# A change to a kernel

A Trainium2 kernel in raw Bass. Each change is traced through the code before it is run; then its result is given, and at the end why.

## The inputs

From the reference program:

~~~python
D_MODEL = 1024
BATCH = 1
SEQ = 256
DEPTH = 1
N_META = 16
CONV_CH = D_MODEL
CONV_WIDTH = 31
RET_HEADS = 4
RET_DK = 256
RET_DV = 512
RET_CHUNK = 128
ROPE_BASE = 10000.0
COLS_CONV = 2 * CONV_CH
COLS_Q = RET_HEADS * RET_DK
COLS_K = RET_HEADS * RET_DK
COLS_V = RET_HEADS * RET_DV
COLS_G = RET_HEADS * RET_DV
COLS_GATE = 2 * D_MODEL
PROJ_COLS = COLS_CONV + COLS_Q + COLS_K + COLS_V + COLS_G + COLS_GATE
N_EXPERTS = 32
TOP_K = 4
D_EXPERT = D_MODEL
SWIGLU_LIMIT = 7.0
SWIGLU_ALPHA = 1.702
EXPERT_BLOCK = 128
EPS = 1e-5
kernel_name = "hybrid_conv_retention_moe_block"
_drawn_inputs = setup_inputs
def setup_inputs(seed: int = 0) -> dict:
    key = jax.random.key(seed)
    ks = jax.random.split(key, 24)
    f32 = jnp.float32
    nrm = lambda k, shape, scale: jax.random.normal(k, shape, f32) * scale
    gain = lambda k, shape: 1.0 + 0.02 * jax.random.normal(k, shape, f32)
    return {
        "x": jax.random.normal(ks[0], (BATCH, SEQ, D_MODEL), f32),
        "meta_tokens": nrm(ks[1], (N_META, D_MODEL), 1.0),
        "norm_mix_w": gain(ks[2], (DEPTH, D_MODEL)),
        "w_in": nrm(ks[3], (DEPTH, D_MODEL, PROJ_COLS), D_MODEL ** -0.5),
        "conv_dw_w": nrm(ks[4], (DEPTH, CONV_WIDTH, CONV_CH), CONV_WIDTH ** -0.5),
        "conv_dw_b": nrm(ks[5], (DEPTH, CONV_CH), 0.02),
        "conv_ln_w": gain(ks[6], (DEPTH, CONV_CH)),
        "conv_ln_b": nrm(ks[7], (DEPTH, CONV_CH), 0.02),
        "w_conv_out": nrm(ks[8], (DEPTH, CONV_CH, D_MODEL), CONV_CH ** -0.5),
        "b_conv_out": nrm(ks[9], (DEPTH, D_MODEL), 0.02),
        "ret_gn_w": gain(ks[10], (DEPTH, RET_HEADS * RET_DV)),
        "w_ret_out": nrm(ks[11], (DEPTH, RET_HEADS * RET_DV, D_MODEL), (RET_HEADS * RET_DV) ** -0.5),
        "w_mix_out": nrm(ks[12], (DEPTH, D_MODEL, D_MODEL), D_MODEL ** -0.5),
        "norm_ffn_w": gain(ks[13], (DEPTH, D_MODEL)),
        "w_router": nrm(ks[14], (DEPTH, D_MODEL, N_EXPERTS), D_MODEL ** -0.5),
        "b_router": nrm(ks[15], (DEPTH, N_EXPERTS), 0.01),
        "w_gate_up": nrm(ks[16], (DEPTH, N_EXPERTS, D_MODEL, 2 * D_EXPERT), D_MODEL ** -0.5),
        "b_gate_up": nrm(ks[17], (DEPTH, N_EXPERTS, 2 * D_EXPERT), 0.02),
        "w_down": nrm(ks[18], (DEPTH, N_EXPERTS, D_EXPERT, D_MODEL), D_EXPERT ** -0.5),
        "b_down": nrm(ks[19], (DEPTH, N_EXPERTS, D_MODEL), 0.02),
        "norm_final_w": gain(ks[20], (D_MODEL,)),
    }
def setup_inputs(seed=0):
    import zlib
    import numpy as np
    out = dict(_drawn_inputs(seed))
    spreads = {}
    factors = {'b_gate_up': 5.497, 'b_down': 6.367, 'norm_final_w': 2.958}
    for name, (base, spread) in spreads.items():
        noise = np.random.default_rng([zlib.crc32(name.encode()), seed]).standard_normal(out[name].shape)
        drawn = base * np.exp(spread * noise) if base else spread * noise
        out[name] = __import__('jax').numpy.asarray(drawn.astype(out[name].dtype))
    for name, factor in factors.items():
        out[name] = (out[name] * factor).astype(out[name].dtype)
    return out
~~~

## The kernel

This version passes the check below. Parts that the changes do not touch are left out, as marked.

~~~python
from contextlib import ExitStack
import concourse.bass as bass
from concourse import mybir
F32 = mybir.dt.float32
I32 = mybir.dt.int32
U32 = mybir.dt.uint32
R32 = mybir.dt.float32r
BF16 = mybir.dt.bfloat16
ALU = mybir.AluOpType
ACT = mybir.ActivationFunctionType
AX_X = mybir.AxisListType.X
P = 128
D = 1024
KC = D // P
META = 16
REAL = 256
TT = REAL // P
# ... lines 18 to 23 left out
VC = DV // P
UNIT = 256
HID = 512
NE = 32
TOPK = 4
SLOTS = 64
MAXB = 48
LOADS = 12
AHEAD = 4
PLACES = 16
FIXED = 28
# ... lines 35 to 41 left out
TAP0, LNW, LNB, BCO, GNW, FNW = 0, 256, 264, 272, 280, 296
NPAR = 304
class Chain:
    def __init__(self, eng, sem):
        self.eng, self.sem, self.base, self.n = eng, sem, 0, 0
# ... lines 47 to 49 left out
    def wait(self, back=0):
# ... lines 51 to 57 left out
def build_block(nc, a, out):
    with ExitStack() as ctx:
        def sb(name, shape, dt=F32):
            return ctx.enter_context(nc.sbuf_tensor(name, shape, dt))
        def sem(name):
            return ctx.enter_context(nc.semaphore(name))
        pb = ctx.enter_context(nc.psum_tensor("pb", [P, 8, 512], F32))
        n_parts, n_rt, n_scratch = 2 * KC * TALL, 5 * VC * REAL, 11296
        late_w = sb("late_w", [P, n_parts + n_rt])
        parts = nc.alloc_sbuf_tensor_at("parts", [P, n_parts], R32, offset=nc.sbuf_base - 4 * (n_parts + n_rt))
        rT = late_w[:, n_parts:n_parts + n_rt].rearrange("p (a b) -> p a b", b=REAL)
        ylo = nc.alloc_sbuf_tensor_at("ylo", [P, 5 * VC, REAL], R32, offset=nc.sbuf_base - 4 * n_rt)
        hx = sb("hx", [P, TT, D])
        cv = sb("cv", [P, KC, REAL])
        cvlo = nc.alloc_sbuf_tensor_at("cvlo", [P, KC, REAL], R32, offset=nc.sbuf_base - 4 * KC * REAL)
        ubuf = sb("ubuf", [P, KC * (PADL + TALL)])
        work = sb("work", [P, n_scratch + 6 * KC * UNIT])
# ... lines 75 to 83 left out
        par = sb("par", [P, NPAR])
        ident = sb("ident", [P, P])
        ones = sb("ones", [P, P])
        before = sb("before", [P, P])
        iota_s = sb("iota_s", [P, SLOTS])
        iota_e = sb("iota_e", [P, NE])
        iota_b = sb("iota_b", [P, MAXB])
        mhalf = sb("mhalf", [P, 1])
# ... lines 92 to 98 stand in the diff
        off = sb("off", [P, MAXB])
        hw = sb("hw", [P, TT, D])
        yhi01 = nc.alloc_sbuf_tensor_at("yhi01", [P, 2 * VC, REAL], R32, offset=nc.sbuf_base - 4 * TT * D)
        hot1 = sb("hot1", [P, TT, SLOTS])
        slotc = sb("slotc", [P, TT])
# ... lines 104 to 115 left out
        xT = ubuf[:, 0:512].rearrange("p (k n) -> p k n", k=KC)
# ... lines 117 to 119 left out
        flat = work[:, 0:n_scratch]
        at = [0]
# ... lines 122 to 151 left out
        prow = dflat[:, 5 * D:5 * D + 384].rearrange("p (a b) -> p a b", a=3)
        junk1 = dflat[:, 5 * D + 384:6 * D + 384]
        sq = flat[:, 0:KC * REAL].rearrange("p (a b) -> p a b", a=KC)
        sga = flat[:, n_scratch - 2 * KC * REAL:n_scratch - KC * REAL].rearrange("p (a b) -> p a b", a=KC)
        sgb = flat[:, n_scratch - KC * REAL:n_scratch].rearrange("p (a b) -> p a b", a=KC)
# ... lines 157 to 162 stand in the diff
        sig = flat[0:SLOTS, 1280:1280 + HID]
        gates = flat[:, 1792:1792 + REAL]
        pick = flat[:, 2048:3072]
        act = pick[0:SLOTS, :].rearrange("p (s n) -> p s n", s=2)
        at[0] = 3072
        wr = tmp(KC, NE)
        brb, nblk, pend = tmp(NE), tmp(NE), tmp(NE)
# ... lines 170 to 183 stand in the diff
        cols = sem("cols")
        colse = sem("colse")
        a_full, b_full = sem("a_full"), sem("b_full")
        a_free, b_free = sem("a_free"), sem("b_free")
        sq_done, vr_done, pow_done, xn_done = (sem(n) for n in ("sq_done", "vr_done", "pow_done", "xn_done"))
# ... lines 189 to 203 left out
            sem(n) for n in ("xc_done", "lsq_done", "lnv_done", "lnp_done", "lnd_done", "lnx_done", "ln_done"))
        gb_done, merged = sem("gb_done"), sem("merged")
# ... lines 206 to 213 stand in the diff
        min_rdy, clip_rdy, sig_rdy, prod_rdy, act_rdy = (
            sem(n) for n in ("min_rdy", "clip_rdy", "sig_rdy", "prod_rdy", "act_rdy"))
        turned, at_rdy = sem("turned"), sem("at_rdy")
        down_done, y_rdy, scat_done = sem("down_done"), sem("y_rdy"), sem("scat_done")
# ... lines 218 to 224 stand in the diff
        w_ro = a["w_ret_out"][0].rearrange("(k p) n -> p k n", p=P)
        w_mo = a["w_mix_out"][0].rearrange("(k p) n -> p k n", p=P)
        w_gu, w_dn = a["w_gate_up"], a["w_down"]
        def expert_src(e, of, i):
            if isinstance(e, int):
                return of[e, i, :, :]
            return of[bass.ds(e, 1), i, :, :].rearrange("o p n -> p (o n)")
# ... lines 232 to 245 left out
        def place_at(n, count=1):
            if n < 4:
                return split_w[:, n * 2 * D:(n + count) * 2 * D]
            if n < 8:
                return late_w[:, (n - 4) * 2 * D:(n - 4 + count) * 2 * D]
            first = n_scratch - 4 * D + (n - 8) * 2 * D
            return work[:, first:first + count * 2 * D]
        block = ctx.enter_context(nc.Block())
        @block.sync
        def _(sp):
# ... lines 256 to 262 left out
            def four(i, e):
                b = (i - 1) // 3
# ... lines 265 to 270 stand in the diff
                sp.dma_start(place_at(AHEAD + n, 2), expert_src(e, of, i // 4)[:, i % 4 * 2 * D:(i % 4 + 2) * 2 * D]).then_inc(l_in[n // 2], 16)
            xr = a["x"][0].rearrange("(t p) n -> p t n", p=P)
            for t in range(TT):
                sp.dma_start(hx[:, t, :], xr[:, t, :]).then_inc(x_in[t], 16)
            sp.dma_start(hm[0:META, :], a["meta_tokens"]).then_inc(meta_in, 16)
            sp.dma_start(wmb, a["norm_mix_w"][0:1, :].to_broadcast([P, D])).then_inc(wmb_in, 16)
# ... lines 277 to 300 left out
            for q in range(3):
                sp.dma_start(brows[q * NE:(q + 1) * NE, 0:2 * D], a["b_gate_up"][0]).then_inc(bias_in, 16)
                sp.dma_start(brows[q * NE:(q + 1) * NE, 2 * D:3 * D], a["b_down"][0]).then_inc(bias_in, 16)
            for i in range(UC):
                load(LCONV + i, w_co, i)
            for n in range(UC):
                if n == 2:
                    sp.wait_ge(a_full, CONV0)
                    sp.wait_ge(b_full, CONV0)
                    four(1, 0)
                load(LMIX + n, w_mo, n)
            sp.wait_ge(a_full, 48)
            sp.wait_ge(b_full, 48)
# ... lines 314 to 335 stand in the diff
            rounds = sp.value_load(nblocks[0:1, 0:1], min_val=NE - 1 - FIXED, max_val=MAXB - 2 - FIXED)
            last = sp.value_load(nblocks[0:1, 1:2], min_val=NE - 1, max_val=MAXB - 2)
            def reload(b, n, e, of, j):
                sp.wait_ge(w_used, LOADS * b + (FIXED * LOADS - 2 * AHEAD + n + 2))
                later_pair(n, e, of, j)
            with sp.Fori(0, rounds) as b:
# ... lines 342 to 346 left out
                reload(b, 6, e1, w_gu, 2)
                reload(b, 8, e0, w_dn, 0)
                reload(b, 10, e0, w_dn, 2)
            el = sp.value_load(table[0:1, bass.ds(last + 1, 1)], min_val=0, max_val=NE - 1)
# ... lines 351 to 357 stand in the diff
                sp.dma_start(outr[:, t, :], osb[:, t, :]).then_inc(out_in, 16)
            sp.wait_ge(out_in, 16 * TT)
        @block.gpsimd
        def _(pool):
            pool.memset(ident[:, :], 0.0).then_inc(consts, 1)
            pool.memset(ones[:, :], 1.0).then_inc(consts, 1)
# ... lines 364 to 379 left out
            pool.memset(stat[:, 18:20], 0.0).then_inc(rope_done, 1)
# ... lines 381 to 405 left out
        def _(pe):
            def copyT(o, i, n):
                return pe.transpose(o, i, ident[0:n, 0:n])
            def keep_busy(n, bank):
                for _ in range(n):
                    pe.matmul(pb[:, bank, 0:P], ident[:, :], ident[:, :], start=True, stop=True, skip_group_check=True)
# ... lines 412 to 426 left out
            def split_project(n, odd, fill, bank, t0, free, full):
                pe.wait_ge(free, 2 * fill)
                for c in range(2):
                    pe.wait_ge(m_lo, n + c)
                    x = 2 * odd + c
                    for j in range(2):
                        for k in range(KC // 2):
                            wh, wl = (w[:, x, k * UNIT + j * P:k * UNIT + (j + 1) * P] for w in (whi, wlo))
                            first, last = c == 0 and k == 0, c == 1 and k == KC // 2 - 1
# ... lines 436 to 550 left out
            def turn_h2(t, half):
                pe.wait_ge(h2_done, 2 * t + half + 1)
# ... lines 553 to 555 left out
            def router(t, half):
                pe.wait_ge(x2e, 2 * t + half + 1)
# ... lines 558 to 560 left out
                if half:
                    ins.then_inc(lgt, 1)
            def gather_first(t, bank, half):
                pe.wait_ge(xf_rdy, t + 1)
                pe.wait_ge(hot_rdy, t + 1)
                for k in range(4 * half, 4 * half + 4):
                    ins = pe.matmul(pb[:, bank, k * SLOTS:(k + 1) * SLOTS], hw[:, t, k * P:(k + 1) * P], hot1[:, t, :],
                                    start=True, stop=True)
                return ins
            pe.wait_ge(a_free, 50)
            for t in range(TT):
                if t:
                    pe.wait_ge(b_free, 50)
                for n in range(UC):
                    s, use = place(LMIX + n)
                    pe.wait_ge(landed[s], 16 * use)
                    for k in range(KC):
                        if t == 0 and n == 0 and k in (0, KC - 2):
                            pe.wait_ge(merged, KC if k else KC - 2)
                        if t and n == 3 and k == KC - 2:
                            pe.wait_ge(route, 1)
                            pe.matmul(pb[:, 0, 0:NE], before[:, :], mask[:, 0, :], start=True, stop=True,
                                      skip_group_check=True).then_inc(rank_done, 1)
                        ins = pe.matmul(pb[:, 2 * t + n // 2, n % 2 * UNIT:(n % 2 + 1) * UNIT], yret[:, k, t * P:(t + 1) * P],
                                        ring[:, s, k, :], start=(k == 0), stop=(k == KC - 1))
                    ins.then_inc(mix_done, 1)
# ... lines 587 to 589 left out
                    if t and n == 2:
                        turn_h2(1, 0)
                        pe.wait_ge(wr_rdy, 1)
                        router(0, 0)
                        router(0, 1)
            router(1, 0)
            turn_h2(1, 1)
            gather_first(0, 5, 0)
            router(1, 1)
            gather_first(0, 5, 1).then_inc(first_done, 1)
            pe.matmul(pb[:, 1, 0:NE], ones[:, :], mask[:, 0, :], start=True, stop=False)
# ... lines 601 to 619 stand in the diff
                def at(n):
# ... lines 621 to 637 stand in the diff
                            ins = pe.matmul(pb[u * SLOTS:(u + 1) * SLOTS, bank, :], xT[:, 2 * i + k, :],
                                            w[:, k, u * HID:(u + 1) * HID], start=(i == 0 and k == 0),
                                            stop=False, skip_group_check=True)
                    if i < 3:
                        ins.then_inc(w_used, 1)
                pe.wait_ge(sel_rdy, sel)
                for u in range(2):
                    ins = pe.matmul(pb[u * SLOTS:(u + 1) * SLOTS, bank, :], pick_e[:, :],
                                    bias3[:, u * D + s * HID:u * D + (s + 1) * HID],
                                    start=False, stop=True, skip_group_check=True)
                ins.then_inc(w_used, 1)
# ... lines 649 to 657 left out
            def down(s, at, n0, i):
# ... lines 659 to 664 left out
                ins.then_inc(w_used, 1)
# ... lines 666 to 671 left out
            def turn_gates():
                for t in range(TT):
                    for c in range(2):
# ... lines 675 to 709 stand in the diff
                turn_gates()
                if more:
# ... lines 712 to 717 stand in the diff
                turn_act(1, 2 * b + 2)
                down(0, at, n0, 1)
# ... lines 720 to 740 stand in the diff
            sc.dma_start(prow[:, 0, :], rows[0][0:P, :]).then_inc(par_in, 16)
            sc.dma_start(prow[0:TAPS * KC - P, 1, :], rows[0][P:TAPS * KC, :]).then_inc(par_in, 16)
# ... lines 743 to 747 left out
            for t in range(3):
# ... lines 749 to 755 left out
                sc.activation(junk1[0:rows_, :], hm[0:META, :] if t == 2 else hx[:, t, :], ACT.Square,
                              accum_out=stat[0:rows_, t:t + 1]).then_inc(sq_done, 1)
            def bias_part(rows):
                sc.activation(bias3[rows, :], brows[rows, :], ACT.Copy).then_inc(b3_step, 1)
# ... lines 760 to 857 left out
            for u in range(RET0 + 2, RET0 + 2 * UC):
                if u == RET0 + 4:
                    sc.wait_ge(xc_done, 2)
                    sc.activation(sq, cv[:, :, :], ACT.Square).then_inc(lsq_done, 1)
                for c in range(2):
                    high(u, c)
            for k in range(KC):
                if k % (KC // 2) == 0:
                    sc.wait_ge(lnx_done, 1 + k // (KC // 2))
                sc.activation(cv[:, k, :], cv[:, k, :], ACT.Silu, scale=par[:, LNW + k:LNW + k + 1],
                              bias=par[:, LNB + k:LNB + k + 1]).then_inc(ln_done, 1)
            for c in range(2):
                part = slice(c * KC // 2, (c + 1) * KC // 2)
                sc.wait_ge(ln_done, (c + 1) * KC // 2)
                sc.activation(cvhi[:, part, :], cv[:, part, :], ACT.Copy).then_inc(cvhi_done, 1)
# ... lines 873 to 877 left out
            for i in (1, 2):
                sc.wait_ge(b3_step, 1 + i)
# ... lines 880 to 885 stand in the diff
                sc.wait_ge(x2t, 2 * t + half + 1)
                sc.activation(xn2T[:, 4 * half:4 * half + 4, t * P:(t + 1) * P],
                              pb[:, 4 + 2 * t + half, :].rearrange("p (k n) -> p k n", n=P), ACT.Copy).then_inc(x2e, 1)
# ... lines 889 to 911 stand in the diff
                sc.wait_ge(min_rdy, n + 1)
                sc.activation(sig, hg, ACT.Sigmoid, scale=ALPHA).then_inc(sig_rdy, 1)
            def act_turned(s, n):
                sc.wait_ge(turned, n)
                sc.activation(actT[:, s, :, :], pb[:, 7, 0:4 * SLOTS].rearrange("p (c n) -> p c n", n=SLOTS),
                              ACT.Copy).then_inc(at_rdy, 1)
            def slot_gates(b):
                sc.wait_ge(ght_done, b + 1)
                sc.wait_ge(hotT_rdy, b + 1)
                sc.activation(gates, pb[:, 4, 0:REAL], ACT.Copy, accum_out=gslot).then_inc(gslot_rdy, 1)
            def weigh(b, used):
                sc.wait_ge(w_used, used)
                sc.wait_ge(scat_done, b + 1)
                sc.wait_ge(gslot_rdy, b + 1)
                sc.activation(ysb, pb[:, 6, :], ACT.Copy, scale=gslot).then_inc(y_rdy, 1)
            sigmoid(1)
            with sc.Fori(0, last) as b:
# ... lines 929 to 934 left out
                weigh(b, LOADS * b + 16)
            sigmoid(2 * last + 2)
            slot_gates(last)
# ... lines 938 to 945 stand in the diff
                              accum_out=stat[:, t:t + 1]).then_inc(sq_done, 1)
        @block.vector
        def _(dve):
            def variance(t, rows, n):
                dve.wait_ge(sq_done, n)
                dve.tensor_scalar(stat[0:rows, 3 + t:4 + t], stat[0:rows, t:t + 1], 1.0 / D, EPS, ALU.mult,
                                  ALU.add).then_inc(vr_done, 1)
            dve.memset(bias3[3 * NE:P, :], 0.0).then_inc(zeroed, 1)
            for c in (22, 23):
                dve.memset(stat[:, c:c + 1], 0.0).then_inc(b_free, 1)
# ... lines 956 to 958 left out
            for t in range(3):
                rows = META if t == 2 else P
                dve.wait_ge(pow_done, t + 1)
                dve.scalar_tensor_tensor(out=xn[0:rows, t, :], in0=hm[0:META, :] if t == 2 else hx[:, t, :],
                                         scalar=stat[0:rows, 6 + t:7 + t], in1=wmb[0:rows, :], op0=ALU.mult,
                                         op1=ALU.mult).then_inc(xn_done, 1)
            def low(u, c):
                dve.wait_ge(m_hi, 2 * u + c + 1)
                dve.tensor_tensor(wlo[:, 2 * (u % 2) + c, :], m_raw(u, c), whi[:, 2 * (u % 2) + c, :].bitcast(F32),
                                  ALU.subtract).then_inc(m_lo, 1)
# ... lines 969 to 1075 left out
            def y_low(h):
                dve.wait_ge(yhi_done, h + 1)
                part = slice((h + 1) * VC, (h + 2) * VC)
# ... lines 1079 to 1149 left out
            for c in range(2):
                m = pb[:, 5:6, 0:REAL].to_broadcast([P, KC // 2, REAL])
                part = cv[:, c * KC // 2:(c + 1) * KC // 2, :]
# ... lines 1153 to 1169 left out
            for c in range(2):
                part = cv[:, c * KC // 2:(c + 1) * KC // 2, :]
                dve.tensor_tensor(part, part, pb[:, 4:5, 0:REAL].to_broadcast([P, KC // 2, REAL]), ALU.mult).then_inc(lnx_done, 1)
            for c in range(2):
                part = slice(c * KC // 2, (c + 1) * KC // 2)
                dve.wait_ge(cvhi_done, c + 1)
                dve.tensor_tensor(cvlo[:, part, :], cv[:, part, :], cvhi[:, part, :].bitcast(F32), ALU.subtract).then_inc(cvlo_done, 1)
# ... lines 1177 to 1182 left out
            for i in range(UC):
# ... lines 1184 to 1188 left out
                for j in range(2):
                    c = 2 * i + j
                    dve.wait_ge(full, 2 * (f // 2) + 1 + j)
                    dve.scalar_tensor_tensor(out=sga[:, c, :], in0=pb[:, 2 * (f % 2) + j, 0:REAL], scalar=par[:, BCO + c:BCO + c + 1],
                                             in1=sga[:, c, :], op0=ALU.add, op1=ALU.mult).then_inc(free, 1)
                    dve.wait_ge(free, 2 * (f // 2 + 1) + 1 + j)
                    dve.tensor_tensor(yret[:, c, :], yret[:, c, :], sga[:, c, :], ALU.add).then_inc(merged, 1)
            dve.wait_ge(b3_step, 1)
            dve.tensor_tensor(brows, brows, bias3[0:3 * NE, :], ALU.subtract).then_inc(b3_step, 1)
            dve.wait_ge(b3_step, 4)
            dve.tensor_tensor(brows[2 * NE:3 * NE, :], brows[2 * NE:3 * NE, :], bias3[2 * NE:3 * NE, :],
                              ALU.subtract).then_inc(b3_step, 1)
            def residual(t, half):
# ... lines 1202 to 1210 stand in the diff
            rt = Chain(dve, route_step)
# ... lines 1212 to 1215 left out
            def choose(t):
                dve.wait_ge(lgt, t + 1)
                dve.wait_ge(pow_done, 4 + t)
                dve.scalar_tensor_tensor(out=lg[:, t, :], in0=pb[:, 4 + 2 * t, 0:NE], scalar=stat[:, 6 + t:7 + t],
                                         in1=brb[:, :], op0=ALU.mult, op1=ALU.add).then_inc(lgt_read, 1)
# ... lines 1221 to 1227 left out
                dve.tensor_reduce(mask[:, t, :], hot4[:, t].rearrange("p k e -> p e k"), AX_X, ALU.add).then_inc(route, 1)
                dve.wait_ge(route, t + 1)
            def settle(t):
                dve.wait_ge(rank_done, t + 1)
# ... lines 1232 to 1237 stand in the diff
            do(dve.tensor_copy(tabf[:, 0:NE], iota_b[:, 0:NE]))
            dve.wait_ge(rout_in, 32)
            weigh_router()
            residual(0, 0)
            residual(0, 1)
            variance(0, P, 4)
# ... lines 1244 to 1250 stand in the diff
            dve.wait_ge(half_done, 1)
            dve.wait_ge(sq_done, 6)
            dve.tensor_scalar(stat[:, 4:5], stat[:, 1:2], 1.0 / D, stat[:, 14:15], ALU.mult, ALU.add).then_inc(vr_done, 1)
# ... lines 1254 to 1256 left out
            def further_blocks():
                cnt = pb[:, 0, NE:2 * NE]
                n_more = MAXB - NE
                dve.wait_ge(rank_done, 3)
# ... lines 1261 to 1265 left out
                dve.tensor_scalar(nblocks[:, 1:2], pend[0:1, NE - 1:NE], float(NE - 1), None, ALU.add).then_inc(table_done, 1)
                dve.tensor_scalar(nblocks[:, 0:1], pend[0:1, NE - 1:NE], float(NE - 1 - FIXED), None, ALU.add).then_inc(table_done, 1)
# ... lines 1268 to 1277 left out
                do(dve.tensor_reduce(off[:, NE:MAXB], c3, AX_X, ALU.add))
                do(dve.tensor_tensor(off[:, NE:MAXB], iota_b[:, 0:n_more], off[:, NE:MAXB], ALU.subtract))
                do(dve.tensor_scalar(off[:, NE:MAXB], off[:, NE:MAXB], 1.0, float(SLOTS), ALU.add, ALU.mult))
                do(dve.memset(off[:, 0:NE], 0.0))
# ... lines 1282 to 1290 stand in the diff
            dve.tensor_copy(xT, pb[:, 5, :].rearrange("p (k n) -> p k n", n=SLOTS)).then_inc(half_done, 1)
            dve.wait_ge(half_done, 2)
            for half in range(2):
                if half:
                    dve.wait_ge(gathered, 1)
# ... lines 1296 to 1306 stand in the diff
                do(dve.tensor_scalar(gate4[:, t, :], gate4[:, t, :], stat[:, 12 + t:13 + t], None, ALU.mult))
                do(dve.tensor_tensor(hot4[:, t], hot4[:, t], gate4[:, t, :].rearrange("p (k o) -> p k o", o=1)
                                     .to_broadcast([P, TOPK, NE]), ALU.mult))
                do(dve.tensor_reduce(gdense[:, t, :], hot4[:, t].rearrange("p k e -> p e k"), AX_X, ALU.add))
            dve.wait_ge(table_done, 4)
            last = dve.value_load(nblocks[0:1, 1:2], min_val=NE - 1, max_val=MAXB - 2)
            def gate_rows(n, e):
                first = isinstance(e, int)
                for t in range(TT):
                    dve.tensor_scalar(gatehot[:, t, :], iota_s[:, :], slot[:, t, e:e + 1] if first else slotc[:, t:t + 1],
                                      gdense[:, t, e:e + 1] if first else gdense[:, t, bass.ds(e, 1)],
                                      ALU.is_equal, ALU.mult).then_inc(gh_rdy, 1)
                dve.wait_ge(gh_rdy, 2 * n + 2)
            def next_rows(n, e):
# ... lines 1321 to 1324 left out
                dve.tensor_scalar(slotc[:, :].rearrange("p (t o) -> p t o", o=1), here, ahead, None,
                                  ALU.subtract).then_inc(slot_step, 1)
# ... lines 1327 to 1330 left out
            def activate(s, n, used):
                dve.wait_ge(w_used, used)
# ... lines 1333 to 1338 left out
                dve.tensor_scalar(hu, pb[SLOTS:P, 4 + s, :], -LIMIT, LIMIT, ALU.max, ALU.min).then_inc(clip_rdy, 1)
                dve.wait_ge(sig_rdy, n)
                dve.tensor_tensor(sig, sig, hg, ALU.mult).then_inc(prod_rdy, 1)
                dve.wait_ge(clip_rdy, n + 1)
                dve.wait_ge(prod_rdy, n)
                dve.scalar_tensor_tensor(out=act[:, s, :], in0=hu, scalar=1.0, in1=sig, op0=ALU.add,
                                         op1=ALU.mult).then_inc(act_rdy, 1)
# ... lines 1346 to 1362 left out
            activate(1, 2 * last + 2, LOADS * last + 8)
            slots_hot(last)
            for t in range(TT):
                variance(t, P, 7 + t)
# ... lines 1367 to 1373 stand in the diff
         "b_gate_up", "w_down", "b_down", "norm_final_w"]
# ... lines 1375 to 1404 left out
~~~

## The check

Each version is built for the chip and then run in the instruction-level simulator with its race detector on. The run must end, and the outputs must be finite and agree with the reference within bounds. A version can fail by a data race, a semaphore race, a deadlock, NaN or inf, wrong values, a read of memory that it has not written, or a refusal by the build. The simulator fills memory that was never written with NaN and refuses most reads of bytes that still belong to an earlier tile. The race detector takes semaphore waits and drains, with what follows from them, as order. Queue order serves between TensorE's matmuls and transposes, except in the row-tile case below; on another engine it does not order a compute instruction's write after an earlier compute instruction's read, whatever the distance. It also counts as data races, when nothing orders them, two engines on one PSUM bank and 32-partition quadrant, reads included; two matmuls from different row tiles of one tiling mode into one bank and quadrant; and two Pool instructions in which different Q7 cores both read or both write the same 16 partitions, the cores being counted from each operand's start partition. A wait on an engine's compute instruction covers its earlier compute instructions. Most reads of SBUF or PSUM bytes last written under another tensor's name are refused, padding included.

## Change 1, to the kernel above

~~~diff
--- before.py
+++ after.py
@@ -92,7 +92,7 @@
         epsc = sb("epsc", [P, 1])
         stat = sb("stat", [P, 24])
         topi = sb("topi", [P, TT, 8], U32)
-        onehot = sb("onehot", [P, TT, SLOTS])
+        onehot = sb("onehot", [P, TT, SLOTS], BF16)
         table = sb("table", [1, MAXB + 1], I32)
         nblocks = sb("nblocks", [1, 2], I32)
         tabf = sb("tabf", [P, MAXB])
@@ -157,6 +157,7 @@
         rflat = late_w[:, n_parts:n_parts + n_rt]
         lnd = flat[:, KC * REAL:(KC + 1) * REAL].rearrange("p (t n) -> p t n", t=TT)
         brows = flat[0:3 * NE, 4096:4096 + 3 * D]
+        x3 = flat[:, 4096:4096 + 3 * D].bitcast(BF16).rearrange("p (q a b) -> p q a b", q=3, a=TT)
         gatehot = flat[:, 0:TT * SLOTS].rearrange("p (a b) -> p a b", a=TT)
         hg = flat[0:SLOTS, 256:256 + HID]
         hu = flat[0:SLOTS, 768:768 + HID]
@@ -170,14 +171,16 @@
         lg, mask, gdense, slot = (tmp(TT, NE) for _ in range(4))
         top, topf, gate4 = tmp(TT, 8), tmp(TT, TOPK), tmp(TT, TOPK)
         assert at[0] <= 4096
-        junk2 = rflat[:, 4096:5120]
+        junk2 = flat[:, 4096 + 2 * D:4096 + 3 * D]
+        rest = rflat[:, 4096:5120]
         xn2T = flat[:, 0:KC * REAL].rearrange("p (a b) -> p a b", a=KC)
         osb = rflat[:, KC * REAL:2 * KC * REAL].rearrange("p (a b) -> p a b", a=TT)
-        nwb = cv[:, :, :].rearrange("p a b -> p (a b)").rearrange("p (a b) -> p a b", a=2)
+        nwb = cv[:, :, :].rearrange("p a b -> p (a b)")[:, 0:D]
         x_in, meta_in, wmb_in = [sem(f"x_in{t}") for t in range(TT)], sem("meta_in"), sem("wmb_in")
         eid_in, par_in, bias_in, tab_in, rout_in, nwb_in = (sem(n) for n in ("eid_in", "par_in", "bias_in", "tab_in", "rout_in", "nwb_in"))
         landed = [sem(f"landed{s}") for s in range(6)]
         e_in = [sem(f"e_in{s}") for s in range(PLACES // 4)]
+        end_in = [sem(f"end_in{i}") for i in range(2)]
         l_in = [sem(f"l_in{s}") for s in range(LOADS // 2)]
         consts = sem("consts")
         masked = sem("masked")
@@ -206,8 +209,8 @@
         h2_done, x2t, x2e, lgt, route = sem("h2_done"), sem("x2t"), sem("x2e"), sem("lgt"), sem("route")
         shift_done, route_step = sem("shift_done"), sem("route_step")
         exp_done, rank_done, table_done = sem("exp_done"), sem("rank_done"), sem("table_done")
-        mix_done, hw_done, half_done, xf_rdy, first_done, wr_rdy = (
-            sem(n) for n in ("mix_done", "hw_done", "half_done", "xf_rdy", "first_done", "wr_rdy"))
+        mix_done, xh_rdy, half_done, xf_rdy, first_done, wr_rdy = (
+            sem(n) for n in ("mix_done", "xh_rdy", "half_done", "xf_rdy", "first_done", "wr_rdy"))
         w_used = sem("w_used")
         lgt_read = sem("lgt_read")
         hid_done = sem("hid_done")
@@ -218,7 +221,7 @@
         ght_done, gslot_rdy, hotT_rdy = sem("ght_done"), sem("gslot_rdy"), sem("hotT_rdy")
         hot_rdy, gathered, xt_rdy = sem("hot_rdy"), sem("gathered"), sem("xt_rdy")
         gh_rdy, sel_rdy, sel_used, slot_step = sem("gh_rdy"), sem("sel_rdy"), sem("sel_used"), sem("slot_step")
-        zeroed, b3_step = sem("zeroed"), sem("b3_step")
+        zeroed, b3_step, x3_rdy, xr_rdy = sem("zeroed"), sem("b3_step"), sem("x3_rdy"), sem("xr_rdy")
         acc_done, fin, out_rdy, out_in = sem("acc_done"), sem("fin"), sem("out_rdy"), sem("out_in")
         w_in = a["w_in"][0].rearrange("(k p) n -> p k n", p=P)
         w_co = a["w_conv_out"][0].rearrange("(k p) n -> p k n", p=P)
@@ -265,6 +268,12 @@
                 of, q = ((w_dn, 0), (w_gu, 1), (w_gu, 0))[i % 3] if i else (w_gu, 0)
                 x = e + (b + 1 if i % 3 == 2 else b) if i else 0
                 sp.dma_start(place_at(4 * (i % 4), 4), expert_src(x, of, q)).then_inc(e_in[i % 4], 16)
+            def pair_of_four(i, e, half):
+                b = (i - 1) // 3
+                of, q = ((w_dn, 0), (w_gu, 1), (w_gu, 0))[i % 3]
+                x = e + (b + 1 if i % 3 == 2 else b)
+                sp.dma_start(place_at(4 * (i % 4) + 2 * half, 2),
+                             expert_src(x, of, q)[:, half * 4 * D:(half + 1) * 4 * D]).then_inc(e_in[i % 4], 16)
             def used(i):
                 return 4 * i + 4
             def later_pair(n, e, of, i):
@@ -314,22 +323,26 @@
             four(0, 0)
             sp.dma_start(wr, a["w_router"][0].rearrange("(k p) n -> p k n", p=P)).then_inc(rout_in, 16)
             sp.dma_start(brb, a["b_router"][0:1, :].to_broadcast([P, NE])).then_inc(rout_in, 16)
-            sp.dma_start(nwb[:, 0, :], a["norm_ffn_w"][0:1, :].to_broadcast([P, D])).then_inc(nwb_in, 16)
-            sp.dma_start(nwb[:, 1, :], a["norm_final_w"].rearrange("(o n) -> o n", o=1)[0:1, :]
+            sp.dma_start(nwb, a["norm_final_w"].rearrange("(o n) -> o n", o=1)[0:1, :]
                          .to_broadcast([P, D])).then_inc(nwb_in, 16)
             sp.wait_ge(merged, KC)
             four(2, 0)
-            sp.wait_ge(mix_done, 8)
-            four(3, 0)
+            for half in range(2):
+                sp.wait_ge(mix_done, 6 + 2 * half)
+                pair_of_four(3, 0, half)
             fours = 3 * FIXED + 1
-            trips = (fours - 5) // 12
-            sp.wait_ge(w_used, used(0))
-            four(4, 0)
+            trips = (fours - 8) // 12
+            for i in range(4, 7):
+                for half in range(2):
+                    sp.wait_ge(w_used, used(i - 4) - 2 + 2 * half)
+                    pair_of_four(i, 0, half)
+            sp.wait_ge(w_used, used(3))
+            four(7, 0)
             with sp.Fori(0, trips) as g:
-                for i in range(5, 17):
+                for i in range(8, 20):
                     sp.wait_ge(w_used, 4 * LOADS * g + used(i - 4))
                     four(i, 4 * g)
-            for i in range(5 + 12 * trips, fours):
+            for i in range(8 + 12 * trips, fours):
                 sp.wait_ge(w_used, used(i - 4))
                 four(i, 0)
             sp.wait_ge(table_done, 4)
@@ -351,7 +364,9 @@
             reload(rounds, 0, el, w_gu, 4)
             reload(rounds, 2, el, w_gu, 6)
             reload(rounds, 4, el, w_dn, 0)
-            reload(rounds, 6, el, w_dn, 2)
+            sp.wait_ge(w_used, LOADS * rounds + (FIXED * LOADS - 2 * AHEAD + 6 + 2))
+            for i in range(2):
+                sp.dma_start(place_at(AHEAD + 6 + i), expert_src(el, w_dn, 0)[:, (2 + i) * 2 * D:(3 + i) * 2 * D]).then_inc(end_in[i], 16)
             outr = out[0].rearrange("(t p) n -> p t n", p=P)
             for t in range(TT):
                 sp.wait_ge(out_rdy, t + 1)
@@ -601,19 +616,21 @@
             keep_busy(3, 2)
             pe.wait_ge(route, 2)
             pe.matmul(pb[:, 1, 0:NE], before[:, :], mask[:, 1, :], start=False, stop=True).then_inc(rank_done, 1)
-            keep_busy(2, 2)
+            pe.matmul(pb[:, 0, NE:2 * NE], ones[:, :], mask[:, 0, :], start=True, stop=False, skip_group_check=True)
+            pe.matmul(pb[:, 0, NE:2 * NE], ones[:, :], mask[:, 1, :], start=False, stop=True,
+                      skip_group_check=True).then_inc(rank_done, 1)
             gather_first(1, 3, 0).then_inc(first_done, 1)
             gather_first(1, 7, 1).then_inc(gathered, 1)
             def gather():
                 for k in range(KC):
-                    for t in range(TT):
-                        ins = pe.matmul(pb[:, 7, k * SLOTS:(k + 1) * SLOTS], hw[:, t, k * P:(k + 1) * P], onehot[:, t, :],
-                                        start=(t == 0), stop=(t == TT - 1))
+                    for n in range(3 * TT):
+                        ins = pe.matmul(pb[:, 7, k * SLOTS:(k + 1) * SLOTS], x3[:, n % 3, n // 3, k * P:(k + 1) * P],
+                                        onehot[:, n // 3, :], start=(n == 0), stop=(n == 3 * TT - 1))
                 ins.then_inc(gathered, 1)
             def fixed_unit(g, j):
                 def at(n):
                     i, part = 3 * j + 1 + n // 4, n % 4
-                    pe.wait_ge(e_in[i % 4], 48 * g + 16 * (i // 4 + 1))
+                    pe.wait_ge(e_in[i % 4], 48 * g + (16 if i < 3 else 32 if i == 3 else 16 * (i // 4 + 2)))
                     return place_at(4 * (i % 4) + part)
                 return at
             def later_unit(i):
@@ -621,17 +638,26 @@
                     pe.wait_ge(l_in[n // 2], 16 * i + 16)
                     return place_at(AHEAD + n)
                 return at
+            def last_unit(i):
+                def at(n):
+                    if n < 6:
+                        return later_unit(i)(n)
+                    pe.wait_ge(end_in[n - 6], 16)
+                    return place_at(AHEAD + n)
+                return at
             def first_unit(n):
                 pe.wait_ge(e_in[0], 16)
                 return place_at(n)
-            def hidden(s, at, n0, sel, n=None, tokens=None):
+            def hidden(s, at, n0, sel, n=None, first=False):
                 bank = 4 + s
                 if n is not None:
                     pe.wait_ge(min_rdy, n)
                     pe.wait_ge(clip_rdy, n)
-                if tokens is not None:
-                    pe.wait_ge(xt_rdy, tokens)
                 for i in range(4):
+                    if first and i == 0:
+                        pe.wait_ge(xh_rdy, 1)
+                    if first and i == 2:
+                        pe.wait_ge(xt_rdy, 1)
                     w = at(n0 + i).rearrange("p (k n) -> p k n", k=2)
                     for k in range(2):
                         for u in range(2):
@@ -675,35 +701,36 @@
                         ins = pe.matmul(pb[c * SLOTS:(c + 1) * SLOTS, 4, t * P:(t + 1) * P], gatehot[:, t, :], ident[:, :],
                                         start=True, stop=True, skip_group_check=True)
                 ins.then_inc(ght_done, 1)
-            def scatter(stop):
+            def add_residual():
+                for t in range(TT):
+                    for c in range(2):
+                        pe.matmul(pb[:, 2 * t + c, :], ident[:, :], hx[:, t, c * 512:(c + 1) * 512],
+                                  start=False, stop=False, skip_group_check=True)
+            def scatter(start=False, stop=False):
                 for t in range(TT):
                     for c in range(2):
                         rows = slice(c * SLOTS, (c + 1) * SLOTS)
                         ins = pe.matmul(pb[:, 2 * t + c, :], hotT[rows, t * P:(t + 1) * P], ysb[rows, :],
-                                        start=False, stop=stop, skip_group_check=True)
+                                        start=start, stop=stop, skip_group_check=True)
+                    if stop:
+                        ins.then_inc(acc_done, 1)
                 return ins
             pe.wait_ge(b3_step, 6)
             pe.wait_ge(zeroed, 1)
-            pe.matmul(pb[:, 0, NE:2 * NE], ones[:, :], mask[:, 0, :], start=True, stop=False, skip_group_check=True)
-            pe.matmul(pb[:, 0, NE:2 * NE], ones[:, :], mask[:, 1, :], start=False, stop=True,
-                      skip_group_check=True).then_inc(rank_done, 1)
-            hidden(0, first_unit, 0, 1, tokens=1)
+            hidden(0, first_unit, 0, 1, first=True)
             pe.wait_ge(table_done, 4)
-            pe.wait_ge(h2_done, 4)
-            for t in range(TT):
-                for c in range(2):
-                    pe.matmul(pb[:, 2 * t + c, :], ident[:, :], hx[:, t, c * 512:(c + 1) * 512],
-                              start=True, stop=False, skip_group_check=True)
             rounds = pe.value_load(nblocks[0:1, 0:1], min_val=NE - 1 - FIXED, max_val=MAXB - 2 - FIXED)
             last = pe.value_load(nblocks[0:1, 1:2], min_val=NE - 1, max_val=MAXB - 2)
-            def first_half(b, at, more):
+            def first_half(b, at, more, first=False):
                 hidden(1, at, 0, b + 1, 2 * b + 1)
                 if more:
                     pe.wait_ge(hot_rdy, 2 * b + 4)
+                    if first:
+                        pe.wait_ge(xr_rdy, 4)
                     gather()
                 pe.wait_ge(hotT_rdy, b + 1)
                 pe.wait_ge(y_rdy, b + 1)
-                scatter(False).then_inc(scat_done, 1)
+                scatter(start=first).then_inc(scat_done, 1)
                 pe.wait_ge(min_rdy, 2 * b + 2)
                 pe.wait_ge(clip_rdy, 2 * b + 2)
                 pe.wait_ge(gh_rdy, 2 * b + 2)
@@ -712,6 +739,8 @@
                     pe.wait_ge(xt_rdy, b + 2)
                 turn_act(0, 2 * b + 1)
                 down_bias()
+                if not more:
+                    add_residual()
             def second_half(b, at, n0):
                 pe.wait_ge(at_rdy, 2 * b + 1)
                 down(0, at, n0, 0)
@@ -720,21 +749,23 @@
                 pe.wait_ge(at_rdy, 2 * b + 2)
                 down(1, at, n0 + 2, 0)
                 down(1, at, n0 + 2, 1)
-            def whole(b, at):
-                first_half(b, at, True)
+            def whole(b, at, first=False):
+                first_half(b, at, True, first)
                 pe.wait_ge(gslot_rdy, b + 1)
                 hidden(0, at, 4, b + 2, 2 * b + 2)
                 second_half(b, at, 8)
-            with pe.Fori(0, FIXED // 4) as g:
+            for j in range(4):
+                whole(j, fixed_unit(0, j), first=(j == 0))
+            with pe.Fori(0, FIXED // 4 - 1) as g:
                 for j in range(4):
-                    whole(4 * g + j, fixed_unit(g, j))
+                    whole(4 * g + (4 + j), fixed_unit(g, 4 + j))
             with pe.Fori(0, rounds) as i:
                 whole(i + FIXED, later_unit(i))
-            first_half(last, later_unit(rounds), False)
-            second_half(last, later_unit(rounds), 4)
+            first_half(last, last_unit(rounds), False)
+            second_half(last, last_unit(rounds), 4)
             pe.wait_ge(hotT_rdy, last + 2)
             pe.wait_ge(y_rdy, last + 2)
-            scatter(True).then_inc(acc_done, 1)
+            scatter(stop=True)
         @block.scalar
         def _(sc):
             rows = {0: a["conv_dw_w"][0].rearrange("w (c p) -> (w c) p", p=P)}
@@ -880,6 +911,7 @@
                 bias_part(slice(i * NE, (i + 1) * NE))
             sc.wait_ge(b3_step, 5)
             bias_part(slice(2 * NE, 3 * NE))
+            sc.wait_ge(b3_step, 6)
             sc.wait_ge(h2_done, 2)
             sc.activation(junk2, hx[:, 0, :], ACT.Square, accum_out=stat[:, 0:1]).then_inc(sq_done, 1)
             def evacuate(t, half):
@@ -889,23 +921,33 @@
             def square_half(half):
                 sc.wait_ge(h2_done, 3 + half)
                 sc.wait_ge(sq_done, 4 + half)
-                sc.activation(junk2[:, 0:512], hx[:, 1, half * 512:(half + 1) * 512], ACT.Square,
+                sc.activation(junk2[:, 512:1024], hx[:, 1, half * 512:(half + 1) * 512], ACT.Square,
                               accum_out=stat[:, 2 - half:3 - half]).then_inc(sq_done, 1)
             def normalize(t):
                 sc.wait_ge(pow_done, 4 + t)
-                sc.wait_ge(hw_done, 2 * t + 2)
-                sc.activation(hw[:, t, :], hw[:, t, :], ACT.Copy, scale=stat[:, 6 + t:7 + t]).then_inc(xf_rdy, 1)
+                sc.wait_ge(h2_done, 2 * t + 2)
+                sc.activation(hw[:, t, :], hx[:, t, :], ACT.Copy, scale=stat[:, 6 + t:7 + t]).then_inc(xf_rdy, 1)
+            def first_part(t):
+                sc.wait_ge(xf_rdy, t + 1)
+                sc.activation(x3[:, 0, t, :], hw[:, t, :], ACT.Copy).then_inc(x3_rdy, 1)
+            def second_part(t, of):
+                sc.wait_ge(xr_rdy, 2 * t + 1)
+                sc.activation(x3[:, 1, t, :], of, ACT.Copy).then_inc(x3_rdy, 1)
             evacuate(0, 0)
             evacuate(0, 1)
             square_half(0)
             normalize(0)
+            first_part(0)
             evacuate(1, 0)
+            second_part(0, rest)
             square_half(1)
             evacuate(1, 1)
             normalize(1)
+            first_part(1)
             for t in range(TT):
                 sc.wait_ge(shift_done, t + 1)
                 sc.activation(gate4[:, t, :], gate4[:, t, :], ACT.Exp, accum_out=stat[:, 10 + t:11 + t]).then_inc(exp_done, 1)
+            second_part(1, hw[:, 1, :])
             sc.wait_ge(table_done, 4)
             last = sc.value_load(nblocks[0:1, 1:2], min_val=NE - 1, max_val=MAXB - 2)
             def sigmoid(n):
@@ -938,8 +980,8 @@
             act_turned(0, 2 * last + 1)
             act_turned(1, 2 * last + 2)
             weigh(last, LOADS * last + 12)
-            sc.wait_ge(acc_done, 1)
             for t in range(TT):
+                sc.wait_ge(acc_done, t + 1)
                 if t:
                     sc.wait_ge(sq_done, 6 + t)
                 sc.activation(junk2, pb[:, 2 * t:2 * t + 2, :].rearrange("p a b -> p (a b)"), ACT.Square,
@@ -1202,9 +1244,6 @@
                 part = slice(half * 512, (half + 1) * 512)
                 dve.wait_ge(mix_done, 4 * t + 2 * half + 2)
                 dve.tensor_tensor(hx[:, t, part], hx[:, t, part], pb[:, 2 * t + half, :], ALU.add).then_inc(h2_done, 1)
-                dve.wait_ge(nwb_in, 32)
-                dve.wait_ge(h2_done, 2 * t + half + 1)
-                dve.tensor_tensor(hw[:, t, part], hx[:, t, part], nwb[:, 0, part], ALU.mult).then_inc(hw_done, 1)
             def weigh_router():
                 col = par[:, FNW:FNW + KC].rearrange("p (k o) -> p k o", o=1).to_broadcast([P, KC, NE])
                 dve.tensor_tensor(wr, wr, col, ALU.mult).then_inc(wr_rdy, 1)
@@ -1232,6 +1271,13 @@
                 do(dve.scalar_tensor_tensor(out=slot[:, t, :], in0=pb[:, t, 0:NE], scalar=1.0, in1=mask[:, t, :],
                                             op0=ALU.add, op1=ALU.mult))
                 dve.tensor_scalar(hot1[:, t, :], iota_s[:, :], slot[:, t, 0:1], None, ALU.is_equal).then_inc(hot_rdy, 1)
+            def rest_of(t, to, parts):
+                dve.wait_ge(x3_rdy, parts)
+                dve.tensor_tensor(to, hw[:, t, :], x3[:, 0, t, :], ALU.subtract).then_inc(xr_rdy, 1)
+            def third_part(t, of, parts):
+                dve.wait_ge(x3_rdy, parts)
+                dve.wait_ge(xr_rdy, 2 * t + 1)
+                dve.tensor_tensor(x3[:, 2, t, :], of, x3[:, 1, t, :], ALU.subtract).then_inc(xr_rdy, 1)
             def shift(t):
                 dve.tensor_scalar(gate4[:, t, :], top[:, t, 0:TOPK], top[:, t, 0:1], None,
                                   ALU.subtract).then_inc(shift_done, 1)
@@ -1244,7 +1290,9 @@
             residual(1, 0)
             dve.wait_ge(sq_done, 5)
             dve.tensor_scalar(stat[:, 14:15], stat[:, 2:3], 1.0 / D, EPS, ALU.mult, ALU.add).then_inc(half_done, 1)
+            rest_of(0, rest, 1)
             choose(0)
+            third_part(0, rest, 2)
             settle(0)
             shift(0)
             residual(1, 1)
@@ -1282,9 +1330,11 @@
             def pick_rows(b):
                 col = tabf[:, b:b + 1] if isinstance(b, int) else tabf[:, bass.ds(b, 1)]
                 dve.tensor_scalar(pick_e[:, :], eid[:, :], col, None, ALU.is_equal).then_inc(sel_rdy, 1)
+            def fnw(k0, k1):
+                return par[:, FNW + k0:FNW + k1].rearrange("p (k o) -> p k o", o=1).to_broadcast([P, k1 - k0, SLOTS])
             def tokens(n):
                 dve.wait_ge(gathered, n)
-                dve.tensor_copy(xT, pb[:, 7, :].rearrange("p (k n) -> p k n", n=SLOTS)).then_inc(xt_rdy, 1)
+                dve.tensor_tensor(xT, pb[:, 7, :].rearrange("p (k n) -> p k n", n=SLOTS), fnw(0, KC), ALU.mult).then_inc(xt_rdy, 1)
             dve.wait_ge(eid_in, 16)
             pick_rows(0)
             dve.wait_ge(first_done, 1)
@@ -1296,11 +1346,13 @@
                 else:
                     dve.wait_ge(first_done, 2)
                 part = xT[:, 4 * half:4 * half + 4, :]
-                ins = dve.tensor_tensor(part, part, pb[:, 3 + 4 * half, half * 4 * SLOTS:(half + 1) * 4 * SLOTS]
-                                        .rearrange("p (k n) -> p k n", n=SLOTS), ALU.add)
-                if half:
-                    ins.then_inc(xt_rdy, 1)
+                dve.tensor_tensor(part, part, pb[:, 3 + 4 * half, half * 4 * SLOTS:(half + 1) * 4 * SLOTS]
+                                  .rearrange("p (k n) -> p k n", n=SLOTS), ALU.add).then_inc(half_done, 1)
+                dve.wait_ge(half_done, 3 + half)
+                dve.tensor_tensor(part, part, fnw(4 * half, 4 * half + 4), ALU.mult).then_inc(xt_rdy if half else xh_rdy, 1)
+            rest_of(1, hw[:, 1, :], 3)
             further_blocks()
+            third_part(1, hw[:, 1, :], 4)
             for t in range(TT):
                 dve.wait_ge(exp_done, t + 1)
                 do(dve.reciprocal(stat[:, 12 + t:13 + t], stat[:, 10 + t:11 + t]))
@@ -1367,7 +1419,7 @@
             for t in range(TT):
                 dve.wait_ge(pow_done, 6 + t)
                 dve.scalar_tensor_tensor(out=osb[:, t, :], in0=pb[:, 2 * t:2 * t + 2, :].rearrange("p a b -> p (a b)"),
-                                         scalar=stat[:, 6 + t:7 + t], in1=nwb[:, 1, :], op0=ALU.mult,
+                                         scalar=stat[:, 6 + t:7 + t], in1=nwb, op0=ALU.mult,
                                          op1=ALU.mult).then_inc(out_rdy, 1)
 NAMES = ["x", "meta_tokens", "norm_mix_w", "w_in", "conv_dw_w", "conv_dw_b", "conv_ln_w", "conv_ln_b", "w_conv_out",
          "b_conv_out", "ret_gn_w", "w_ret_out", "w_mix_out", "norm_ffn_w", "w_router", "b_router", "w_gate_up",
~~~

### Trace

**Step 1. The hunks in order.**
- Buffers: `onehot` becomes BF16. `x3` is a bf16 view of `flat[:, 4096:7168]`, [P,3,2,1024]. `junk2` moves to `flat[:, 6144:7168]`; its old bytes become `rest`. `nwb` shrinks to the first D columns of `cv`.
- Semaphores: `end_in`, `xh_rdy`, `x3_rdy` and `xr_rdy` are added; `hw_done` goes.
- SP: `pair_of_four` for fours 3 to 6, trips from 8, one nwb DMA instead of two, final pair split onto `end_in`.
- PE: count matmuls into bank 0 moved up, `gather` with 6 bf16 matmuls per k, new `e_in` values, `last_unit`, split token wait in `hidden`, residual added at the end, first scatter with start, four units peeled, `acc_done` per t.
- ACT: wait on `b3_step` 6, `normalize` from `hx`, `first_part`, `second_part`, per-t `acc_done`.
- DVE: the nwb product and its waits removed, `rest_of` and `third_part` added, `fnw` multiplied into `xT`, final `in1=nwb`.

**Step 2. Are the x3 bytes free?** `brows` covers the same columns. Its last reads are DVE's at `b3_step` 5 and ACT's at 6, and ACT now waits for 6 before the first square. Place 8 starts at 11296-4096 = 7200, above 7168. `x3[:,2,0]` is the first 512 words of `junk2`, and `x3[:,2,1]` the last 512. Square 0 covers both, but `third_part(0)` waits for `x3_rdy` 2, later on ACT. Both half squares write words 512 to 1023, and `third_part(1)` waits for `x3_rdy` 4, after them. The final squares follow `acc_done`, after every gather. `rest` is at late_w 8448 to 9472, and places 4 to 7 end at 8192. These overlaps close.

**Step 3. Handshakes of the split.** ACT: `first_part(0)` gives x3_rdy 1. DVE `rest_of(0)` gives xr_rdy 1, ACT `second_part(0)` gives 2, DVE `third_part(0)` gives xr_rdy 2. For t=1 the values are x3_rdy 3, xr_rdy 3, x3_rdy 4, xr_rdy 4. `second_part(0)` sits behind `evacuate(1, 0)`, which needs PE's `turn_h2(1, 0)`, which needs h2_done 3 from `residual(1, 0)`, earlier on DVE. No cycle appears. `rest_of(1)` overwrites `hw[:, 1, :]` in place; PE's reads are in `gather_first(1, ...)`, and DVE passed `gathered` 1 in the half loop. PE's first gather waits for `xr_rdy` 4, which carries ACT's four writes with it.

**Step 4. Values.** Three bf16 parts recover fp32 closely. `hw` no longer carries the norm weight; `fnw` multiplies per partition and k, the layout `weigh_router` already uses on `par`. `half_done` runs 1, 2, 3, 4, matching waits 2 and `3 + half`. Half 0 covers xT k 0 to 3 and raises `xh_rdy`; `hidden` uses these in i=0,1, then waits for `xt_rdy` 1. Each product has at most one PSUM tensor input.

**Step 5. Bank 0 counts moved.** Could PE write bank 0 while DVE reads the rank in `settle(0)`? PE first waits for `route` 2. DVE raises that in `choose(1)`, after `settle(0)`, if the omitted lines keep that order; `route` 2 is t=1's mask. Rank counts stay 2 for bank 1 and 3 for the totals.

**Step 6. Accumulators.** The first scatter with start=True clears each of banks 0 to 3 once and writes all 512 columns. Later scatters and `add_residual` add. In `scatter`, bank 2t+c always takes row tile c. PE waited for `table_done` 4 before it, and for `xt_rdy` 1, covering bank 3's reader. The removed wait on `h2_done` 4 for `hx` is replaced by `xf_rdy` 2, since `normalize(1)` waits for h2_done 4.

**Step 7. Expert loads.** e_in[3] receives 32 from four 3; four 7 makes 48 = 16*(1+2). e_in[0]: 16, then 48 after four 4, then 64 for four 8 = 16*(2+2). Each of the six PE trips adds 48. Four 4 halves wait for w_used 2 and 4, four 5 for 6 and 8, four 6 for 10 and 12. Trips: (85-8)//12 = 6, leaving 80 to 84, and the PE's last fixed four is 3*27+3 = 84. Four 3's first half lands on 15392 to 19488, ring slots 2 and 3. `place` is not printed, but four 2 already covers slots 0 and 1 during the mix, so with cyclic placement those slots hold mix units 0 and 1, done at mix_done 6. The end pair: n=6,7 wait for `end_in[0]`, `end_in[1]`, each 16.

**Step 8. The removed waits.** The block taken from `residual` held `dve.wait_ge(nwb_in, 32)` and a wait on `h2_done`. The first covered both DMAs, the `norm_final_w` one included. That DMA still runs: `sp.dma_start(nwb, ...norm_final_w...).then_inc(nwb_in, 16)`. Its reader is DVE's final `scalar_tensor_tensor` with `in1=nwb`. Who waits for it? In the closing stretch the printed lines are `activate(1, ...)`, `slots_hot(last)`, the variance loop (1363 to 1366), then `for t`, `dve.wait_ge(pow_done, 6 + t)` and the read. None names `nwb_in`, and no other printed line does on any engine.

**Step 9. Could another wait imply it?** SP issues later DMAs (`four(2, 0)` and onward) whose semaphores PE awaits. The Trainium skill's page "DMA: Bandwidth & Descriptors" says completion is not FIFO per issuing engine: a later k = 1 DMA's full count says nothing about an earlier k = 16 DMA's other 15 engines, and the ordering a kernel author has is the completion semaphore. The `pow_done` chain leads to PE and those other loads, never to `nwb_in`. So the DMA write into `cv` and DVE's read are unordered. In time the DMA would land long before, so values would be right; the detector judges order. An unseen wait for 32 would hang, since only 16 arrives, but no printed line shows one.

**Step 10. Weighing.** The other accesses close on printed lines, apart from the noted placement and order in omitted ones. The one fault is present on every schedule: the final norm weight is read with no wait on its DMA. The forecast is a data race on the `nwb` bytes. The doubt is whether the detector credits order within one DMA queue, or an omitted line waits.

Verdict before the run: it fails with a data race (chance of passing: 21 in 100).

### Result

The version passed the check. It also gave the right result on a Trainium2 chip.

## Why change 1 passed

A near version failed with a data race:

~~~text
RaceCondition: Single-core race (core 0)
WRITE(work) without proper synchronization with prior op READ(work) which is Activation instruction #223, but this WRITE is only synchronized with Activation instructions through #222.
Prior Instruction I-4418 : ACT Activation wait:S[b3_step]>=5 out=[dt.bfloat16@bias3_set+196608:[[3072, 32], [1, 3072]]] in=[dt.float32@work_set+1513472:[[23584, 32], [1, 3072]], 0, 1, 0] func=ActivationFunctionType.Copy  update:S[b3_step]++1
[cut]
~~~

From that version to this one (the hunks that bear on the fault; 8 others are left out):

~~~diff
--- before.py
+++ after.py
@@ -908,4 +912,5 @@
             sc.wait_ge(b3_step, 5)
             bias_part(slice(2 * NE, 3 * NE))
+            sc.wait_ge(b3_step, 6)
             sc.wait_ge(h2_done, 2)
             sc.activation(junk2, hx[:, 0, :], ACT.Square, accum_out=stat[:, 0:1]).then_inc(sq_done, 1)
~~~

The place that broke in the near version was the reuse of the `brows` bytes. `junk2` now lies on `flat[:, 6144:7168]`, and `brows` covers columns 4096 to 7168 on 96 partitions. The last reader is `bias_part(slice(2 * NE, 3 * NE))`, which waits for `b3_step` 5 and raises it to 6. The next ACT write there is the first square into `junk2`.

The added `sc.wait_ge(b3_step, 6)` makes that write wait for the read to finish. The near version lacks only this line at that point. Its message names a `work` read of 32 partitions by 3072 elements, with `wait:S[b3_step]>=5` and `S[b3_step]++1`. That is this `bias_part`. The message does not name the writer. It is likely the first square, since `evacuate` writes `flat[:, 0:2048]`, and the writes of `x3` come later behind other semaphores. The rule comes from the check: on an engine other than TensorE, queue order does not order a compute instruction's write after an earlier compute instruction's read.

In the kernel before the change, `junk2` was in `rflat`, so the square did not touch `brows`.

The final read of `nwb` has no printed wait of its own. The checker's order there likely comes through PE's waits on later SP loads.

The trace in hindsight. Step 2 found the protecting line correctly. The false turn is in steps 9 and 10. Step 8 rightly saw that `dve.wait_ge(nwb_in, 32)` went and that no printed line replaces it. Step 9 then took "completion is not FIFO per issuing engine" as the detector's rule for every later DMA, though the page gives it of a later k = 1 DMA after a k = 16 one.

Later SP loads raise `e_in`, `l_in` and `end_in`. PE waits on them, for example `pe.wait_ge(end_in[n - 6], 16)`, before `acc_done`. ACT and then DVE follow before `in1=nwb`. The DMA page says that an SDMA engine's semaphore increment lands only after every earlier write from that engine, and these loads, like the `nwb` one, cover 128 partitions and so use all 16 engines; if the checker credits this, the read is ordered for it. This is likely, as no message shows it.

The DMA page still names the completion semaphore as the ordering a kernel author has. One correct chip run fits a load issued long before its use, and proves no order. Step 10 should have weighed this doubt higher than "present on every schedule". The counts in steps 2, 3 and 7 hold.

To carry over. When a scratch buffer moves onto bytes an earlier instruction of the same non-TensorE engine reads, find the wait on that read's increment or on that of a later compute instruction of that engine, or a drain between. When a DMA's wait is removed, judge the checker by its stated rule and the chip by the DMA page, separately.
